# A change to a kernel

A Trainium2 kernel in raw Bass. Each change is traced through the code before it is run; then its result is given, and at the end why.

## The inputs

From the reference program:

~~~python
D_MODEL = 1024
BATCH = 1
SEQ = 1024
DEPTH = 1
D_MIX = D_MODEL
D_A = D_MIX // 2
D_B = D_MIX - D_A
HEAD_DIM = 64
N_GROUPS_A = D_A // HEAD_DIM
N_GROUPS_B = D_B // HEAD_DIM
K_SHORT = 3
K_CONFORMER = 31
K_FFN = 3
D_FF = 2816
D_IN = 3 * D_A + 2 * D_B
RMS_EPS = 1e-6
LN_EPS = 1e-5
DEPTH_2 = 2
N_A = DEPTH_2 // 2
N_B = DEPTH_2 - N_A
EXPAND = 2
A_WIDTH = EXPAND * D_MODEL
POOL_WINDOWS = (2, 4, 8, 16)
N_POOL_GROUPS = len(POOL_WINDOWS)
GROUP_WIDTH = A_WIDTH // N_POOL_GROUPS
N_HEADS = D_MODEL // HEAD_DIM
N_KV_HEADS = max(1, N_HEADS // 8)
GQA_GROUPS = N_HEADS // N_KV_HEADS
B_WIDTH = N_HEADS * HEAD_DIM
WINDOW = 128
BLOCK = 128
N_BUCKETS = 32
MAX_DISTANCE = 128
EPS = 1e-6
NEG_INF = -1e30
_drawn_inputs = setup_inputs
def setup_inputs(seed=0):
    out = dict(first_inputs(seed))
    for name, value in second_inputs(seed + 1).items():
        if name != "x":
            out[name + "_2"] = value
    return out
def setup_inputs(seed=0):
    import zlib
    import numpy as np
    out = dict(_drawn_inputs(seed))
    spreads = {}
    factors = {'conv_b_b': 4.085,
     'ln_b_b': 7.492,
     'norm_g_2': 4.152,
     'ada_b_2': 3.799,
     'a_scale_2': 3.038,
     'kv_norm_g_2': 8.0,
     'kv_ada_b_2': 8.0,
     'b_sinks_2': 64.0,
     'rel_bias_2': 3.25}
    for name, (base, spread) in spreads.items():
        noise = np.random.default_rng([zlib.crc32(name.encode()), seed]).standard_normal(out[name].shape)
        drawn = base * np.exp(spread * noise) if base else spread * noise
        out[name] = __import__('jax').numpy.asarray(drawn.astype(out[name].dtype))
    for name, factor in factors.items():
        out[name] = (out[name] * factor).astype(out[name].dtype)
    return out
~~~

## The kernel

This version passes the check below. Parts that the changes do not touch are left out, as marked.

~~~python
import math
from contextlib import ExitStack
import concourse.bass as bass
from concourse import mybir
P = 128
D = 1024
S = 1024
HALF = S // 2
KT = D // P
DM = 512
MT = DM // P
DFF = 2816
# ... lines 13 to 16 left out
HEADS, HD = 16, 64
BLOCK = 128
# ... lines 19 to 22 left out
VEC = {}
# ... lines 24 to 27 left out
    VEC[_name] = _at
    _at += _n
NVEC = _at
# ... lines 31 to 40 left out
FFN_SLAB, POOL_SLAB, ATT_SLAB = 28, 94, 150
# ... lines 42 to 44 left out
OUT_TILE = 16 + 24
# ... lines 46 to 49 left out
Z_TILE = Q_TILE + 16
# ... lines 51 to 99 left out
def build(nc, x_in, vec_in, slab_in, ada_in, c_in, rel_in, sink_in, row_scratch, skew_scratch, out):
    f32, f32r = mybir.dt.float32, mybir.dt.float32r
    ACT, ALU, AX = mybir.ActivationFunctionType, mybir.AluOpType, mybir.AxisListType
    root = ExitStack()
    with root:
        def sb(scope, name, shape, dt=f32):
            return scope.enter_context(nc.sbuf_tensor(name, shape, dt))
        def sem(name):
            return root.enter_context(nc.semaphore(name))
        X = sb(root, "stream", [P, KT, S])
        HH = sb(root, "norm_hi", [P, KT, S], f32r)
        HL = sb(root, "norm_lo", [P, KT, S], f32r)
        WH = [sb(root, f"w_hi{n}", [P, 1024], f32r) for n in range(6)]
        WL = [sb(root, f"w_lo{n}", [P, 1024], f32r) for n in range(6)]
        RAW = [sb(root, f"w_raw{n}", [P, 1024]) for n in range(2)]
        vec = sb(root, "vec", [P, NVEC])
        ones = sb(root, "ones", [P, P])
# ... lines 117 to 120 left out
        eps = sb(root, "eps", [P, 3])
        zero = sb(root, "zero", [P, 1])
        scrap = sb(root, "scrap", [P, 1])
        sinks = sb(root, "sinks", [P, HEADS])
        top = sb(root, "top", [P, 4, 4])
        neg_top = sb(root, "neg_top", [P, 4, 4])
# ... lines 127 to 132 stand in the diff
            UB = [sb(s, f"glu{n}", [P, 1056]) for n in range(5)]
            rel = sb(s, "rel", [HEADS, BUCKETS])
            by_distance = sb(s, "by_distance", [HEADS, RLEN])
        with ExitStack() as s:
            FYH = sb(s, "ffn_y_hi", [P, 3, S], f32r)
# ... lines 138 to 144 stand in the diff
            SZ = sb(s, "pool_gate", [P, 2, S])
            GYH = sb(s, "pool_y_hi", [P, 2, S], f32r)
            GYL = sb(s, "pool_y_lo", [P, 2, S], f32r)
            T = [sb(s, f"temp{n}", [P, 1044]) for n in range(3)]
        with ExitStack() as s:
            Q = sb(s, "q_then_o", [P, KT, S])
            KD = [sb(s, f"keys{n}", [P, S]) for n in range(2)]
# ... lines 152 to 158 stand in the diff
        V = [w[:, :].rearrange("p (b c) -> p b c", b=NB) for w in (WH[2], WL[2])]
        PT = [w[:, :].rearrange("p (k h q) -> p k (h q)", k=2, h=4) for w in (WH[3], WL[3])]
        VT = PB[0][:, :, :].rearrange("p a b -> p (a b)")
        psum = root.enter_context(nc.psum_tensor("psum", [P, 8, 512], f32))
        bank = [psum[:, n, :] for n in range(8)]
        ACC = psum[:, 6:8, :].rearrange("p a b -> p (a b)")
# ... lines 165 to 172 left out
        tiles = sem("tiles")
        act_read, dve_read = sem("act_read"), sem("dve_read")
        dve_step = sem("dve_step")
        mix_square, mix_summed = sem("mix_square"), sem("mix_summed")
# ... lines 177 to 183 stand in the diff
        prod_done, my_done, my_hi, my_lo = sem("prod_done"), sem("my_done"), sem("my_hi"), sem("my_lo")
        ln_sum, ln_centred, ln_square, ln_added, ln_var, ln_root, ln_rstd, ln_scaled, ln_silu = (
            sem(n) for n in ("ln_sum", "ln_centred", "ln_square", "ln_added", "ln_var", "ln_root", "ln_rstd",
# ... lines 187 to 192 left out
        v_turned, v_hi, v_split, ident_zero, ident_done = (
            sem(n) for n in ("v_turned", "v_hi", "v_split", "ident_zero", "ident_done"))
# ... lines 195 to 197 left out
        az_done, ay_hi, ay_lo, out_done = sem("az_done"), sem("ay_hi"), sem("ay_lo"), sem("out_done")
        def hs(half):
            return slice(HALF * half, HALF * half + HALF)
        def body(t, half=None):
            return t[:, 16:16 + S] if half is None else t[:, 16 + HALF * half:16 + HALF * half + HALF]
        def slot(n):
            return body(T[(n % 4) // 2], n % 2)
        def v(name, n=0):
            return vec[:, VEC[name] + n:VEC[name] + n + 1]
        MIX, FFN, FIN1, POOL, KV, ATT, FIN2 = range(7)
        SUMS_BEFORE = {FFN: 0, FIN1: 1, KV: 2, FIN2: 3}
        STATS_BEFORE = {MIX: 0, FFN: 1, POOL: 2, FIN1: 3, KV: 4, FIN2: 5}
        APPLIED_BEFORE = {MIX: 0, FFN: 16, FIN1: 32, POOL: 32, KV: 48, ATT: 64, FIN2: 80}
        def squares(n, m):
# ... lines 212 to 218 stand in the diff
        def chunks(u, chunk=0):
            return sum(2 - first_chunk(w) for w in range(u)) + max(0, chunk - first_chunk(u))
# ... lines 221 to 227 stand in the diff
            if n == FFN:
                return v("ffn_g", k)
            if n == FIN1:
                return v("fin1_g", k)
            if n == FIN2:
                return v("fin2_g", k)
            at = KT * {POOL: 0, KV: 1, ATT: 2}[n] + k
            return gains[:, at:at + 1]
# ... lines 236 to 271 left out
        def _(gp):
# ... lines 273 to 284 left out
            def lows(first, last):
                for g in range(first, last):
                    lower(g, g, SLAB_PLACE[g])
# ... lines 288 to 290 left out
            def sums(n, free=None, first=0, last=16):
                if free:
                    gp.wait_ge(*free)
                base = SUMS_BEFORE[n]
                for m in range(first, last):
                    half, k = divmod(m, 8)
                    dst = sum_place(n, half)
                    if k == 0:
                        continue
                    gp.wait_ge(square_done, 16 * base + m + 1)
                    if k > 1:
# ... lines 302 to 307 stand in the diff
                    gp.wait_ge(my_done, 2 * j)
                else:
                    gp.wait_ge(norm_done, 16)
                for half in range(2):
                    gp.wait_ge(act_read, 16 + 6 * j + 3 + half)
# ... lines 313 to 318 stand in the diff
                                            MYH[j // 2][:, j % 2, hs(half)].bitcast(f32), ALU.subtract).then_inc(my_lo, 1)
            for half in range(2):
                dst = body(T[2], half)
                for j in range(1, MT):
                    gp.wait_ge(ln_square, MT * half + j + 1)
# ... lines 324 to 330 stand in the diff
            lows(POOL_SLAB, POOL_SLAB + 2)
            sums(FIN1, (f_lo, FT + 1))
            lows(POOL_SLAB + 2, POOL_SLAB + 6)
# ... lines 334 to 346 stand in the diff
                gp.wait_ge(inv_done, u + 1)
                nc.gpsimd.tensor_tensor(PB[u % 4][:, :, lo:], PB[u % 4][:, :, lo:],
                                        total[:, u % 4, :].unsqueeze(2).to_broadcast([P, 4, 2 * BLOCK - lo]),
                                        ALU.mult).then_inc(normed, 1)
                if u in (8, 16):
                    g = ATT_SLAB + 12 + u // 8
# ... lines 353 to 362 stand in the diff
        def _(pe):
            def products(dst, terms):
                for n, (wh, wl, xh, xl) in enumerate(terms):
# ... lines 366 to 369 left out
            def stat(n, half):
                if n == MIX:
                    for k in range(KT):
                        pe.wait_ge(mix_square, 8 * half + k + 1)
# ... lines 374 to 385 stand in the diff
                    cols = slice(P * k, P * k + P)
                    terms.append((WH[place][:, cols], WL[place][:, cols], HH[:, k, hs(half)], HL[:, k, hs(half)]))
                products(bank[t % 4] if at is None else at, terms).then_inc(tiles, 1)
# ... lines 389 to 394 left out
            def gated_pair(t, g, norm, before=()):
                pe.wait_ge(slab_ready, g + 2)
                place = SLAB_PLACE[g]
                for half in range(2):
# ... lines 399 to 408 stand in the diff
                        for n in range(2):
                            dst, wh, wl = bank[(t + 2 * half + n) % 4], WH[place + n][:, cols], WL[place + n][:, cols]
                            nc.tensor.matmul(dst, wh, xh, start=k == 0, stop=False)
# ... lines 412 to 425 left out
            def down_job(t, g, place, own_base, before, yh, yl, norm=None, between=None):
                pe.wait_ge(slab_ready, g + 2)
                for j in range(16):
# ... lines 429 to 436 stand in the diff
                                                  yh[:, r, hs(half)], yl[:, r, hs(half)]) for r in range(2)]
                             ).then_inc(tiles, 1)
# ... lines 439 to 443 left out
            for n in range(6):
                pair_job(16 + 4 * n, 8 + 2 * n, SLAB_PLACE[8 + 2 * n], 16 + 4 * n, [(act_read, 16 + 4 * n)],
# ... lines 446 to 462 stand in the diff
                    pe.wait_ge(my_lo, 4 * n + (4 if n < 2 else 2 + 2 * (m // 8)))
            for n in range(4):
                down_job(OUT_TILE + 16 * n, 20 + 2 * n, SLAB_PLACE[20 + 2 * n], 16 * n,
# ... lines 466 to 502 left out
            def pool_turn(i, first_turn=False, last_turn=False):
                g, a, d = POOL_SLAB + 14 * i, 128 + 16 * i, 240 + 40 * i
                def input_slab(n, j, reader, count):
                    pe.wait_ge(slab_ready, g + n + 1)
                    for half in range(2):
                        pe.wait_ge(reader, count + half)
# ... lines 509 to 519 stand in the diff
# ... lines 520 to 538 left out
                def down(n, j, first):
                    pe.wait_ge(slab_ready, g + n + 2)
                    place = SLAB_PLACE[POOL_SLAB + n]
                    for m in range(16):
# ... lines 543 to 550 stand in the diff
                            pe.wait_ge(dve_read, d + (4 if first else 24) + m - 3)
                        cols = slice(P * e, P * e + P)
                        products(bank[(j + m) % 4], [(WH[place + r][:, cols], WL[place + r][:, cols],
# ... lines 554 to 649 left out
            for j in range(32):
                half, n, e = j // 16, j // 8 % 2, j % 8
                if j in (0, 8):
                    pe.wait_ge(ay_lo, 6 + 2 * n)
# ... lines 654 to 659 stand in the diff
                products(bank[(t + j) % 4], [(WH[place + r][:, cols], WL[place + r][:, cols],
# ... lines 661 to 666 stand in the diff
            def weight_hi(g, at, place, refill):
                if refill is not None:
                    act.wait_ge(tiles, refill)
                act.wait_ge(raw_ready[at % 2], 8 * (g - at % 2) + 16)
                nc.scalar.copy(WH[place][:, :], RAW[at % 2][:, :]).then_inc(w_hi_done, 1)
            def weight_his(first, last):
                for g in range(first, last):
                    weight_hi(g, g, SLAB_PLACE[g], refill_after(g) if g >= 6 else None)
            def square(n, m):
# ... lines 676 to 683 left out
                at = 14 * SUMS_BEFORE[n] + 7 * half
                if k >= 2:
# ... lines 686 to 700 stand in the diff
                loads[0] += 1
# ... lines 702 to 711 stand in the diff
                if shift(n, k) is None:
                    nc.scalar.copy(HH[:, k, hs(half)], piece(n, m)).then_inc(hi_done, 1)
                else:
                    nc.scalar.activation(HH[:, k, hs(half)], piece(n, m), ACT.Identity, bias=shift(n, k)
                                         ).then_inc(hi_done, 1)
            def norm_after_down(n, reads):
                for m in range(16):
# ... lines 719 to 724 left out
# ... lines 725 to 732 stand in the diff
                act.wait_ge(tiles, count + 1)
                nc.scalar.activation(dst, bank[b], func, scale=scale).then_inc(act_read, 1)
# ... lines 735 to 783 left out
            for half in range(2):
                for j in range(MT):
# ... lines 786 to 788 left out
                    else:
                        act.wait_ge(ln_added, max(j, 1))
# ... lines 791 to 802 stand in the diff
                act.wait_ge(ln_silu, m + 1)
                nc.scalar.copy(MYH[j // 2][:, j % 2, hs(half)], c).then_inc(my_hi, 1)
            norm_after_down(FFN, 48)
# ... lines 806 to 850 left out
            for half in range(2):
                act.wait_ge(f_mul, FT + half)
                act.wait_ge(tiles, POOL_TILE - 32 + 8 * half + 8)
                nc.scalar.copy(FYH[:, 2, hs(half)], bank[6 + half]).then_inc(f_hi, 1)
            weight_his(POOL_SLAB, POOL_SLAB + 2)
# ... lines 856 to 869 stand in the diff
            for half in range(2):
                mean_root(FIN1, half)
            act.wait_ge(lo_done, APPLIED_BEFORE[POOL] + 16)
# ... lines 873 to 993 left out
            for m in range(16):
# ... lines 995 to 998 left out
# ... lines 999 to 1009 stand in the diff
            def step(ins):
                steps[0] += 1
                ins.then_inc(dve_step, 1)
# ... lines 1013 to 1039 stand in the diff
                dve.wait_ge(hi_done, APPLIED_BEFORE[n] + m + 1)
                src = piece(n, m)
                if shift(n, k) is None:
                    ins = nc.vector.tensor_tensor(HL[:, k, hs(half)], src, HH[:, k, hs(half)].bitcast(f32), ALU.subtract)
                else:
                    ins = nc.vector.scalar_tensor_tensor(HL[:, k, hs(half)], src, shift(n, k),
                                                         HH[:, k, hs(half)].bitcast(f32), ALU.add, ALU.subtract)
                ins.then_inc(lo_done, 1)
            def apply(n, first=0):
# ... lines 1049 to 1078 stand in the diff
                for j in range(16):
                    half, e = divmod(j, 8)
                    dve.wait_ge(tiles, t + j + 1)
                    part = X[:, e, hs(half)]
# ... lines 1083 to 1144 left out
            for j in range(MT):
                conv_taps(*turns[3 * j:3 * j + 2])
                conv_taps(*turns[3 * j + 1:3 * j + 3])
# ... lines 1148 to 1155 stand in the diff
                    dve.wait_ge(act_read, 16 + 6 * j + 5 + half)
                    y = body(T[0], half)
                    nc.vector.tensor_tensor(y, y, body(T[1], half), ALU.mult).then_inc(my_done, 1)
# ... lines 1159 to 1162 left out
            def add_out(n, behind=None):
                if n:
                    dve.wait_ge(dve_read, 16 * n)
                for m in range(16):
                    half, e = divmod(m, 8)
                    dve.wait_ge(tiles, OUT_TILE + 16 * n + m + 1)
                    part = X[:, e, hs(half)]
                    nc.vector.tensor_tensor(part, bank[(OUT_TILE + m) % 4], part, ALU.add).then_inc(dve_read, 1)
                    if behind:
                        behind(m)
            def centre(m):
                half, j = divmod(m, MT)
                dve.wait_ge(ln_sum, half + 1)
                c = body(UB[(j + 4) % 5], half)
# ... lines 1177 to 1189 stand in the diff
                nc.vector.tensor_tensor(MYL[j // 2][:, j % 2, hs(half)], body(UB[(j + 4) % 5], half),
                                        MYH[j // 2][:, j % 2, hs(half)].bitcast(f32), ALU.subtract).then_inc(my_lo, 1)
# ... lines 1192 to 1222 stand in the diff
                    dve.wait_ge(f_lo, f)
                dve.wait_ge(act_read, a + (2 if last else 3))
                ins = nc.vector.tensor_scalar(ACC, T[0][:, 15:15 + S], taps(0), None, ALU.mult)
# ... lines 1226 to 1280 left out
            nc.vector.tensor_tensor(gains[:, 0:KT], gains[:, 0:KT], vec[:, VEC["fin1_g"]:VEC["fin1_g"] + KT], ALU.mult
                                    ).then_inc(gains_done, 1)
# ... lines 1283 to 1297 left out
            last_low(1)
# ... lines 1299 to 1331 stand in the diff
                for n in range(4):
# ... lines 1333 to 1350 left out
                                            ALU.subtract).then_inc(p_done, 1)
# ... lines 1352 to 1360 stand in the diff
# ... lines 1361 to 1377 left out
                if g == GROUPS - 1:
# ... lines 1379 to 1385 stand in the diff
                dve.wait_ge(v_hi, n + 1)
# ... lines 1387 to 1444 left out
            for j in range(32):
# ... lines 1446 to 1448 left out
                dve.wait_ge(tiles, first + j + 1)
                part = X[:, e, hs(half)]
                nc.vector.scalar_tensor_tensor(part, bank[(first + j) % 4], mods[:, GATE1 + e:GATE1 + e + 1], part,
# ... lines 1452 to 1464 stand in the diff
# ... lines 1465 to 1471 left out
    def columns(a):
        return np.asarray(a).reshape(-1, P).T
# ... lines 1474 to 1514 left out
    vec = np.concatenate([columns(norm_mix_g), taps(np.asarray(conv_a_w)[0]), taps(np.asarray(conv_b_w)[0]),
                          columns(conv_b_b), columns(ln_b_g), columns(ln_b_b), columns(norm_ffn_g),
                          taps(np.asarray(conv_ffn_w)[0]), columns(norm_final_g), columns(norm_g_2),
                          columns(ada_b_2), columns(kv_ada_b_2), columns(a_scale_2), columns(kv_norm_g_2),
                          columns(final_g_2)], axis=1)
# ... lines 1520 to 1540 left out
~~~

## The check

Each version is built for the chip and then run in the instruction-level simulator with its race detector on. The run must end, and the outputs must be finite and agree with the reference within bounds. A version can fail by a data race, a semaphore race, a deadlock, NaN or inf, wrong values, a read of memory that it has not written, or a refusal by the build. The simulator fills memory that was never written with NaN and refuses most reads of bytes that still belong to an earlier tile.

## Change 1, to the kernel above

~~~diff
--- before.py
+++ after.py
@@ -127,6 +127,9 @@
         sink_gap = sb(root, "sink_gap", [P, 4, 4])
         sink_exp = sb(root, "sink_exp", [P, 4, 4])
         total = sb(root, "total", [P, 4, 4])
+        ident = sb(root, "ident", [P, P])
+        stat_col = sb(root, "stat_column", [P, 2, 4])
+        gain_sq = sb(root, "fin1_gain_squared", [P, KT])
         with ExitStack() as s:
             MYH = [sb(s, f"mix_y_hi{n}", [P, 2, S], f32r) for n in range(2)]
             MYL = [sb(s, f"mix_y_lo{n}", [P, 2, S], f32r) for n in range(2)]
@@ -138,7 +141,7 @@
             FYL = sb(s, "ffn_y_lo", [P, 3, S], f32r)
             ADA = sb(s, "ada_raw", [P, 6, 1024])
             c_act = sb(s, "c_act", [P, D])
-            SQ_GAINED, SUM_PLAIN = ADA[:, 4, :], ADA[:, 5, :]
+            SUM_PLAIN = ADA[:, 5, :]
         with ExitStack() as s:
             PH = sb(s, "pooled_hi", [P, 4, S], f32r)
             PL = sb(s, "pooled_lo", [P, 4, S], f32r)
@@ -152,7 +155,6 @@
             with ExitStack() as s2:
                 BIAS = sb(s2, "bias", [P, 8, 2 * BLOCK])
                 PB = [sb(s2, f"probs{n}", [P, 4, 2 * BLOCK]) for n in range(4)]
-                ident = sb(s2, "ident", [P, P])
             AYH = sb(s, "att_y_hi", [P, 2, S], f32r)
             AYL = sb(s, "att_y_lo", [P, 2, S], f32r)
             AZ = sb(s, "att_gate", [P, 2, S])
@@ -177,7 +179,9 @@
         square_done, sum_done, stat_done, root_done, rstd_done = (
             sem(n) for n in ("square_done", "sum_done", "stat_done", "root_done", "rstd_done"))
         table_loaded = sem("table_loaded")
-        gained_square, gained_sum, sums_joined = (sem(n) for n in ("gained_square", "gained_sum", "sums_joined"))
+        gained_sum, squared_gain = sem("gained_sum"), sem("squared_gain")
+        spread_done, rstd_copied = sem("spread_done"), sem("rstd_copied")
+        taps_done, ln_pre, ln_spread = sem("taps_done"), sem("ln_pre"), sem("ln_spread")
         norm_done, hi_done, lo_done = sem("norm_done"), sem("hi_done"), sem("lo_done")
         stream_normed, pool_normed, stream_gained = sem("stream_normed"), sem("pool_normed"), sem("stream_gained")
         glu_done, conv_done, first_tap = sem("glu_done"), sem("conv_done"), sem("first_tap")
@@ -212,7 +216,7 @@
             return body(T[0], m % 2)
         def mix_squares(m):
             return body(UB[(m % 8) // 2], m % 2)
-        POOL_FROM = 13
+        POOL_FROM = 14
         LN_ORDER = [(half, 2 * pair + e) for pair in range(MT // 2) for half in range(2) for e in range(2)]
         def first_chunk(u):
             return 1 if (u % 16) // 2 == 0 else 0
@@ -221,7 +225,13 @@
         def sum_place(n, half):
             return SUM_PLAIN[:, hs(half)] if n == FIN1 else body(T[2], half)
         def piece(n, m):
-            return body(T[1], m % 2) if n != ATT and m < 8 else slot(m)
+            if n != MIX:
+                return bank[6 + m % 2]
+            return body(T[1], m % 2) if m < 8 else slot(m)
+        def stat_bank(n, half):
+            return bank[(6 if n == FIN1 else 4) + half]
+        def spreads(n, half):
+            return 2 * STATS_BEFORE[n] - 2 + half + 1
         def gain(n, k):
             if n == MIX:
                 return v("mix_g", k)
@@ -302,6 +312,10 @@
                         gp.wait_ge(sum_done, 14 * base + 7 * half + k - 1)
                     nc.gpsimd.tensor_tensor(dst, squares(n, m - 1) if k == 1 else dst, squares(n, m), ALU.add
                                             ).then_inc(sum_done, 1)
+            nc.gpsimd.memset(ident[:, :], 1.0).then_inc(ident_zero, 1)
+            gp.wait_ge(ident_zero, 1)
+            nc.gpsimd.affine_select(out=ident[:, :], in_=ident[:, :], compare_op=ALU.is_equal, fill=0.0, base=0,
+                                    pattern=[[-1, P]], channel_multiplier=1).then_inc(ident_done, 1)
             lows(0, 14)
             for j in range(MT):
                 if j:
@@ -313,6 +327,16 @@
                     nc.gpsimd.tensor_tensor(body(T[2], half), body(T[0], half), body(T[1], half), ALU.mult
                                             ).then_inc(prod_done, 1)
                 lows(14 + 3 * j, 17 + 3 * j)
+                if j == MT - 1:
+                    gp.wait_ge(taps_done, MT)
+                    for n in range(1, MT):
+                        gp.wait_ge(conv_done, n + 1)
+                        for half in range(2):
+                            part = body(T[2], half)
+                            if n > 1:
+                                gp.wait_ge(ln_pre, 2 * n - 3 + half)
+                            nc.gpsimd.tensor_tensor(part, body(UB[4], half) if n == 1 else part,
+                                                    body(UB[(n + 4) % 5], half), ALU.add).then_inc(ln_pre, 1)
                 for half in range(2):
                     gp.wait_ge(my_hi, 2 * j + half + 1)
                     nc.gpsimd.tensor_tensor(MYL[j // 2][:, j % 2, hs(half)], body(T[0], half),
@@ -324,7 +348,9 @@
                     if j > 1:
                         gp.wait_ge(ln_added, 3 * half + j - 1)
                     nc.gpsimd.tensor_tensor(dst, slot(0) if j == 1 else dst, slot(j), ALU.add).then_inc(ln_added, 1)
-            lows(26, FFN_SLAB + 6)
+            lows(26, FFN_SLAB + 2)
+            sums(FFN)
+            lows(FFN_SLAB + 2, FFN_SLAB + 6)
             with gp.Fori(0, FFN_LOOPS) as i:
                 for n in range(FFN_SLAB + 6, FFN_SLAB + 12):
                     lower(n + 6 * i, n, SLAB_PLACE[n])
@@ -334,13 +360,10 @@
             with gp.Fori(0, GROUPS - 1) as i:
                 for n in range(POOL_SLAB + 6, POOL_SLAB + 20):
                     lower(n + 14 * i, n, SLAB_PLACE[n])
-            lows(ATT_SLAB - 8, ATT_SLAB + 8)
+            lows(ATT_SLAB - 8, ATT_SLAB + 2)
+            sums(KV)
+            lows(ATT_SLAB + 2, ATT_SLAB + 8)
             straight(ATT_SLAB + 8, ATT_SLAB + 9)
-            gp.wait_ge(lo_done, APPLIED_BEFORE[ATT] + 16)
-            nc.gpsimd.memset(ident[:, :], 1.0).then_inc(ident_zero, 1)
-            gp.wait_ge(ident_zero, 1)
-            nc.gpsimd.affine_select(out=ident[:, :], in_=ident[:, :], compare_op=ALU.is_equal, fill=0.0, base=0,
-                                    pattern=[[-1, P]], channel_multiplier=1).then_inc(ident_done, 1)
             straight(ATT_SLAB + 9, ATT_SLAB + 13)
             for u in range(32):
                 lo = BLOCK if (u % 16) // 2 == 0 else 0
@@ -353,10 +376,10 @@
                     straight(g, g + 1)
             gp.wait_ge(mixed, 32)
             straight(ATT_SLAB + 15, NSLAB)
-            sums(FIN2, (az_done, 8), last=8)
+            sums(FIN2, (az_done, 8), last=15)
             for m in range(POOL_FROM, 16):
                 gp.wait_ge(stream_gained, m - POOL_FROM + 1)
-                gp.wait_ge(rstd_done, 2 * STATS_BEFORE[FIN2] + 2)
+                gp.wait_ge(rstd_copied, 1)
                 part = X[:, m - 8, hs(1)]
                 nc.gpsimd.tensor_tensor(part, part, body(T[2], 1), ALU.mult).then_inc(pool_normed, 1)
         @block.tensor
@@ -374,12 +397,33 @@
                         nc.tensor.matmul(bank[4 + half], ones[:, :], mix_squares(8 * half + k), start=k == 0,
                                          stop=k == KT - 1).then_inc(mix_summed if k < KT - 1 else stat_done, 1)
                     return
-                if n == POOL:
-                    pe.wait_ge(sums_joined, half + 1)
+                sums = 14 * SUMS_BEFORE[FIN1 if n == POOL else n] + 7 * half + 7
+                if n == FIN2 and half:
+                    pe.wait_ge(sum_done, sums - 1)
+                    pe.wait_ge(square_done, 16 * SUMS_BEFORE[FIN2] + 16)
+                    terms = [(sum_place(n, half), ones), (squares(n, 15), ones)]
+                elif n == POOL:
+                    pe.wait_ge(sum_done, sums)
+                    pe.wait_ge(gained_sum, 8 * half + 8)
+                    terms = [(body(T[2], half), ones), (SUM_PLAIN[:, hs(half)], eps)]
                 else:
-                    pe.wait_ge(sum_done, 14 * SUMS_BEFORE[n] + 7 * half + 7)
-                nc.tensor.matmul(bank[(6 if n == FIN1 else 4) + half], ones[:, :], sum_place(n, half), start=True, stop=True
-                                 ).then_inc(stat_done, 1)
+                    pe.wait_ge(sum_done, sums)
+                    terms = [(sum_place(n, half), ones)]
+                columns(stat_bank(n, half), terms).then_inc(stat_done, 1)
+            def columns(dst, terms):
+                for b in range(4):
+                    for n, (summed, weight) in enumerate(terms):
+                        last = nc.tensor.matmul(dst[:, b:b + 1], summed[:, P * b:P * b + P], weight[:, 0:1],
+                                                start=n == 0, stop=n == len(terms) - 1)
+                return last
+            def across(dst, half):
+                for b in range(4):
+                    last = nc.tensor.matmul(dst[:, P * b:P * b + P], stat_col[:, half, b:b + 1].to_broadcast([P, P]),
+                                            ident[:, :], start=True, stop=True)
+                return last
+            def spread(n, half):
+                pe.wait_ge(rstd_done, 2 * STATS_BEFORE[n] + half + 1)
+                across(stat_bank(n, half), half).then_inc(spread_done, 1)
             def slab_tile(t, place, half, at=None):
                 terms = []
                 for k in range(KT):
@@ -399,10 +443,13 @@
                     for reader, count in before:
                         pe.wait_ge(reader, count - 2 + 2 * half)
                     for k in range(KT):
-                        if half == 0 and k == 3 and norm != ATT:
+                        if half == 0 and norm == MIX and k == 3:
                             stat(norm, 1)
-                        if half == 0 and norm == POOL and k in (5, 6):
-                            stat(FIN1, k - 5)
+                        if half == 0 and norm not in (MIX, ATT):
+                            if k == 4:
+                                stat(norm, 1)
+                            if k == 7:
+                                spread(norm, 1)
                         pe.wait_ge(lo_done, APPLIED_BEFORE[norm] + 8 * half + k + 1)
                         cols = slice(P * k, P * k + P)
                         xh, xl = HH[:, k, hs(half)], HL[:, k, hs(half)]
@@ -429,8 +476,10 @@
                     half, e = divmod(j, 8)
                     if between:
                         between(j)
-                    if norm is not None and j == (13 if norm == POOL else 10):
+                    if norm is not None and j == 11:
                         stat(norm, 0)
+                    if norm is not None and j == 13:
+                        spread(norm, 0)
                     freed(j, dve_read, own_base, before)
                     cols = slice(P * e, P * e + P)
                     products(bank[(t + j) % 4], [(WH[place + r][:, cols], WL[place + r][:, cols],
@@ -446,17 +495,19 @@
                          crossed=False)
             def ln_sums(n, m):
                 if (n, m) == (0, 4):
-                    pe.wait_ge(conv_done, MT)
                     for half in range(2):
-                        for j in range(MT):
-                            last = nc.tensor.matmul(bank[4 + half], ones[:, :], body(UB[(j + 4) % 5], half),
-                                                    start=j == 0, stop=j == MT - 1)
-                        last.then_inc(ln_sum, 1)
-                if (n, m) in ((0, 12), (1, 2)):
+                        pe.wait_ge(ln_pre, 2 * MT - 3 + half)
+                        nc.tensor.matmul(bank[4 + half], ones[:, :], body(T[2], half), start=True, stop=True
+                                         ).then_inc(ln_sum, 1)
+                if (n, m) in ((0, 11), (0, 15)):
+                    half = m // 15
+                    pe.wait_ge(ln_added, 3 * half + 3)
+                    columns(bank[4 + half], [(body(T[2], half), ones)]).then_inc(ln_var, 1)
+                if (n, m) in ((0, 14), (1, 2)):
                     half = n
-                    pe.wait_ge(ln_added, 3 * half + 3)
-                    nc.tensor.matmul(bank[4 + half], ones[:, :], body(T[2], half), start=True, stop=True
-                                     ).then_inc(ln_var, 1)
+                    pe.wait_ge(ident_done, 1)
+                    pe.wait_ge(ln_rstd, half + 1)
+                    across(bank[4 + half], half).then_inc(ln_spread, 1)
             def out_between(n, m):
                 ln_sums(n, m)
                 if m % 8 == 0:
@@ -509,11 +560,15 @@
                         slab_tile(j + half, SLAB_PLACE[POOL_SLAB + n], half)
                 if first_turn:
                     gated_pair(0, g, POOL, [(dve_read, d)])
+                    for half in range(2):
+                        stat(FIN1, half)
                     pe.wait_ge(slab_ready, g + 3)
                     for half in range(2):
                         pe.wait_ge(act_read, a + 1 + 2 * half)
                         slab_tile(4 + half, SLAB_PLACE[POOL_SLAB + 2], half)
                     input_slab(3, 6, act_read, a + 3)
+                    for half in range(2):
+                        spread(FIN1, half)
                 else:
                     for n in range(4):
                         if n < 2:
@@ -543,8 +598,10 @@
                         half, e = divmod(m, 8)
                         if e == 0:
                             pe.wait_ge(gy_lo, 8 * i + (0 if first else 4) + 2 * half + 2)
-                        if last_turn and not first and m == 10:
+                        if last_turn and not first and m == 11:
                             stat(KV, 0)
+                        if last_turn and not first and m == 13:
+                            spread(KV, 0)
                         if first and m < 4:
                             pe.wait_ge(act_read, a + 16 - 3 + m)
                         else:
@@ -654,6 +711,8 @@
                     pe.wait_ge(slab_ready, g + 2 * n + 2)
                 if j == 19:
                     stat(FIN2, 0)
+                if j == 21:
+                    spread(FIN2, 0)
                 freed(j, dve_read, d, before)
                 place, cols = SLAB_PLACE[g + 2 * n], slice(P * e, P * e + P)
                 yh, yl = ((AYH, AYL), (HH, HL))[n]
@@ -661,6 +720,8 @@
                                               yh[:, r, hs(half)], yl[:, r, hs(half)]) for r in range(2)]
                          ).then_inc(tiles, 1)
             stat(FIN2, 1)
+            spread(FIN2, 1)
+            across(bank[7], 1).then_inc(spread_done, 1)
         @block.scalar
         def _(act):
             loads = [0]
@@ -686,15 +747,9 @@
                     act.wait_ge(sum_done, at + k - 2 + (1 if k == 2 else 0))
                 elif half == 1:
                     act.wait_ge(sum_done, at + k - 1)
+                if n == FIN1 and m >= 2:
+                    act.wait_ge(gained_sum, m - 1)
                 nc.scalar.activation(squares(n, m), X[:, k, hs(half)], ACT.Square).then_inc(square_done, 1)
-            def square_gained(m):
-                half, k = divmod(m, 8)
-                if k >= 2:
-                    act.wait_ge(gained_sum, 7 * half + k - 2 + (1 if k == 2 else 0))
-                elif half == 1:
-                    act.wait_ge(gained_sum, k + 6)
-                nc.scalar.activation(SQ_GAINED[:, hs(m % 2)], X[:, k, hs(half)], ACT.Square, scale=gain(FIN1, k)
-                                     ).then_inc(gained_square, 1)
             def load_roots():
                 act.wait_ge(setup_done, 1)
                 nc.scalar.activation(scrap[:, :], eps[:, 0:1], ACT.Sqrt).then_inc(table_loaded, 1)
@@ -702,10 +757,12 @@
                 act.wait_ge(table_loaded, loads[0])
             def mean_root(n, half):
                 act.wait_ge(stat_done, 2 * STATS_BEFORE[n] + half + 1)
-                dst = sum_place(n, half)
                 bias = eps[:, 2:3] if n == POOL else eps[:, 0:1]
-                nc.scalar.activation(dst, bank[(6 if n == FIN1 else 4) + half], ACT.Sqrt, bias=bias, scale=1.0 / D
-                                     ).then_inc(root_done, 1)
+                if n == MIX:
+                    dst, src = sum_place(n, half), bank[4 + half]
+                else:
+                    dst, src = stat_col[:, half, :], stat_bank(n, half)[:, 0:4]
+                nc.scalar.activation(dst, src, ACT.Sqrt, bias=bias, scale=1.0 / D).then_inc(root_done, 1)
             def hi(n, m):
                 half, k = divmod(m, 8)
                 act.wait_ge(norm_done, APPLIED_BEFORE[n] + m + 1)
@@ -725,8 +782,9 @@
                     if m >= 11:
                         hi(n, m - 11)
                 hi(n, 5)
+                hi(n, 6)
                 mean_root(n, 1)
-                for m in range(6, 16):
+                for m in range(7, 16):
                     hi(n, m)
             def read_tile(t, dst, func=ACT.Copy, scale=1.0):
                 count, b = t if isinstance(t, tuple) else (t, t % 4)
@@ -791,12 +849,13 @@
                     nc.scalar.activation(slot(j), body(UB[(j + 4) % 5], half), ACT.Square).then_inc(ln_square, 1)
             for half in range(2):
                 act.wait_ge(ln_var, half + 1)
-                nc.scalar.activation(body(T[2], half), bank[4 + half], ACT.Sqrt, bias=eps[:, 1:2], scale=1.0 / DM
-                                     ).then_inc(ln_root, 1)
+                nc.scalar.activation(stat_col[:, half, :], bank[4 + half][:, 0:4], ACT.Sqrt, bias=eps[:, 1:2],
+                                     scale=1.0 / DM).then_inc(ln_root, 1)
             for m, (half, j) in enumerate(LN_ORDER):
-                if m % 4 == 0:
-                    act.wait_ge(tiles, OUT_TILE + 16 * (1 + j // 2))
-                    weight_his(26 + 2 * (m // 4), 28 + 2 * (m // 4))
+                if m % 2 == 0:
+                    act.wait_ge(tiles, OUT_TILE + (16, 16, 24, 32)[m // 2])
+                if m in (0, 6):
+                    weight_his(26 + 2 * (m // 6), 28 + 2 * (m // 6))
                 c = body(UB[(j + 4) % 5], half)
                 act.wait_ge(ln_scaled, m + 1)
                 nc.scalar.activation(c, c, ACT.Silu, bias=v("ln_b", j), scale=v("ln_g", j)).then_inc(ln_silu, 1)
@@ -856,14 +915,15 @@
             for m in range(16):
                 act.wait_ge(dve_read, 224 + m + 1)
                 square(FIN1, m)
-                square_gained(m)
                 if m == 2:
                     load_roots()
-                if m == 11:
+                if m == 9:
                     mean_root(POOL, 0)
-            for m in range(16):
+                if m >= 14:
+                    hi(POOL, m - 14)
+            for m in range(2, 16):
                 hi(POOL, m)
-                if m == 5:
+                if m == 6:
                     mean_root(POOL, 1)
                 if m in (7, 9):
                     weight_his(POOL_SLAB + m - 5, POOL_SLAB + m - 3)
@@ -999,11 +1059,15 @@
                 if m == 7:
                     mean_root(FIN2, 0)
             act.wait_ge(square_done, 16 * SUMS_BEFORE[FIN2] + 16)
-            for m in range(POOL_FROM, 16):
+            def last_gain(m):
                 part = X[:, m - 8, hs(1)]
                 nc.scalar.activation(part, part, ACT.Identity, bias=zero[:, :], scale=gain(FIN2, m - 8)
                                      ).then_inc(stream_gained, 1)
+            last_gain(14)
             mean_root(FIN2, 1)
+            last_gain(15)
+            act.wait_ge(spread_done, spreads(FIN2, 1) + 1)
+            nc.scalar.copy(body(T[2], 1), bank[7]).then_inc(rstd_copied, 1)
         @block.vector
         def _(dve):
             steps = [0]
@@ -1013,27 +1077,20 @@
                 dve.wait_ge(dve_step, steps[0])
             def rstd(n, half):
                 dve.wait_ge(root_done, 2 * STATS_BEFORE[n] + half + 1)
-                dst = sum_place(n, half)
+                dst = sum_place(n, half) if n == MIX else stat_col[:, half, :]
                 nc.vector.reciprocal(dst, dst).then_inc(rstd_done, 1)
-            def add_square(n, m):
-                half, k = divmod(m, 8)
-                if k == 0:
-                    return
-                dst = body(T[2], half)
-                dve.wait_ge(square_done, 16 * SUMS_BEFORE[n] + m + 1)
-                if k > 1:
-                    dve.wait_ge(sum_done, 14 * SUMS_BEFORE[n] + 7 * half + k - 1)
-                nc.vector.tensor_tensor(dst, squares(n, m - 1) if k == 1 else dst, squares(n, m), ALU.add
-                                        ).then_inc(sum_done, 1)
             def scaled(n, m):
                 half, k = divmod(m, 8)
-                if k == 0:
-                    dve.wait_ge(rstd_done, 2 * STATS_BEFORE[KV if n == ATT else n] + half + 1)
-                if n == ATT or m >= 10:
+                if k == 0 and n == MIX:
+                    dve.wait_ge(rstd_done, half + 1)
+                elif k == 0:
+                    dve.wait_ge(spread_done, spreads(KV if n == ATT else n, half))
+                if n == MIX and m >= 10:
                     dve.wait_ge(lo_done, APPLIED_BEFORE[n] + m - 3)
-                elif 2 <= m < 8:
+                elif (2 <= m < 8) if n == MIX else (m >= 2 or n == ATT):
                     dve.wait_ge(lo_done, APPLIED_BEFORE[n] + m - 1)
-                nc.vector.scalar_tensor_tensor(piece(n, m), X[:, k, hs(half)], gain(n, k), body(T[2], half),
+                nc.vector.scalar_tensor_tensor(piece(n, m), X[:, k, hs(half)], gain(n, k),
+                                               body(T[2], half) if n == MIX else bank[4 + half],
                                                ALU.mult, ALU.mult).then_inc(norm_done, 1)
             def low(n, m):
                 half, k = divmod(m, 8)
@@ -1049,30 +1106,29 @@
                 for m in range(first, 16):
                     if m == 8 and n != ATT:
                         low(n, 7)
-                        rstd(n, 1)
+                        if n == MIX:
+                            rstd(n, 1)
                         scaled(n, 8)
                         continue
                     scaled(n, m)
+                    if m == 7 and n not in (MIX, ATT):
+                        rstd(n, 1)
                     if m:
                         low(n, m - 1)
                 low(n, 15)
             def apply_early(n, j):
-                if 2 <= j <= 8:
-                    add_square(n, j - 1)
                 if j == 10:
                     rstd(n, 0)
                 if j >= 11:
                     scaled(n, j - 11)
                 if j >= 12:
                     low(n, j - 12)
-                if j >= 10:
-                    add_square(n, j - 1)
             def norm_stream(n, m):
                 half, k = divmod(m, 8)
                 if k == 0:
-                    dve.wait_ge(rstd_done, 2 * STATS_BEFORE[n] + half + 1)
+                    dve.wait_ge(spread_done, spreads(n, half))
                 part = X[:, k, hs(half)]
-                r = sum_place(n, half)
+                r = stat_bank(n, half)
                 nc.vector.scalar_tensor_tensor(part, part, gain(n, k), r, ALU.mult, ALU.mult).then_inc(stream_normed, 1)
             def add_down(t, b0, d, gate=None, behind=None):
                 dve.wait_ge(dve_read, d)
@@ -1148,8 +1204,9 @@
                 dve.wait_ge(first_tap, j + 1)
                 step(nc.vector.scalar_tensor_tensor(body(T[0]), T[2][:, 16:16 + S], v("conv_a", 3 * j + 1), body(T[0]),
                                                     ALU.mult, ALU.add))
-                step(nc.vector.scalar_tensor_tensor(body(T[0]), T[2][:, 17:17 + S], v("conv_a", 3 * j + 2), body(T[0]),
-                                                    ALU.mult, ALU.add))
+                nc.vector.scalar_tensor_tensor(body(T[0]), T[2][:, 17:17 + S], v("conv_a", 3 * j + 2), body(T[0]),
+                                               ALU.mult, ALU.add).then_inc(taps_done, 1)
+                dve.wait_ge(taps_done, j + 1)
                 if j == MT - 1:
                     conv_taps(*turns[3 * j + 2:3 * j + 4])
                 for half in range(2):
@@ -1177,13 +1234,13 @@
                 nc.vector.scalar_tensor_tensor(c, bank[4 + half], -1.0 / DM, c, ALU.mult, ALU.add).then_inc(ln_centred, 1)
             def ln_rstds(half):
                 dve.wait_ge(ln_root, half + 1)
-                nc.vector.reciprocal(body(T[2], half), body(T[2], half)).then_inc(ln_rstd, 1)
+                nc.vector.reciprocal(stat_col[:, half, :], stat_col[:, half, :]).then_inc(ln_rstd, 1)
             def ln_scale(m):
                 half, j = LN_ORDER[m]
-                dve.wait_ge(ln_rstd, half + 1)
+                dve.wait_ge(ln_spread, half + 1)
                 dve.wait_ge(ln_centred, 2 * MT)
                 c = body(UB[(j + 4) % 5], half)
-                nc.vector.tensor_tensor(c, c, body(T[2], half), ALU.mult).then_inc(ln_scaled, 1)
+                nc.vector.tensor_tensor(c, c, bank[4 + half], ALU.mult).then_inc(ln_scaled, 1)
             def ln_low(m):
                 half, j = LN_ORDER[m]
                 dve.wait_ge(my_hi, 8 + m + 1)
@@ -1192,31 +1249,27 @@
             def behind_first(m):
                 if 4 <= m < 12:
                     centre(m - 4)
+                elif m == 12:
+                    ln_rstds(0)
             def behind_second(m):
-                if m == 1:
-                    ln_rstds(0)
-                elif m == 2:
-                    ln_scale(0)
-                    ln_scale(1)
-                elif m == 4:
+                if m == 0:
                     ln_rstds(1)
-                elif m in (6, 7):
-                    ln_low(m - 6)
-                elif m in (8, 9):
-                    ln_scale(m - 6)
-                elif m in (11, 12):
-                    ln_low(m - 9)
-                elif m > 12:
-                    ln_scale(m - 9)
+                elif m in (1, 2, 3):
+                    ln_scale(m - 1)
+                elif m in (4, 6, 8, 10):
+                    ln_low((m - 4) // 2)
+                elif m in (5, 7, 9, 11, 13):
+                    ln_scale(3 + (m - 5) // 2)
+                elif m > 13:
+                    ln_low(m - 10)
+            def behind_third(m):
+                if m in (1, 2):
+                    ln_low(m + 5)
             add_out(0, behind_first)
             add_out(1, behind_second)
-            ln_scale(7)
-            for m in range(4, 8):
-                ln_low(m)
-            add_out(2)
+            add_out(2, behind_third)
             dve.wait_ge(ln_scaled, 2 * MT)
             add_out(3, lambda m: apply_early(FFN, m))
-            add_square(FFN, 15)
             apply(FFN, 5)
             def ffn_conv(f, a, first_step, taps, free=True, last=False):
                 if free:
@@ -1299,33 +1352,31 @@
             dve.wait_ge(f_lo, FT + 1)
             def add_gained(m):
                 half, k = divmod(m, 8)
-                dst = body(T[2], half)
-                if k:
-                    dve.wait_ge(gained_square, m + 1)
-                    if k > 1:
-                        dve.wait_ge(gained_sum, 7 * half + k - 1)
-                    nc.vector.tensor_tensor(dst, SQ_GAINED[:, hs(0)] if k == 1 else dst, SQ_GAINED[:, hs(m % 2)], ALU.add
-                                            ).then_inc(gained_sum, 1)
-            def join_sums(half):
-                dve.wait_ge(gained_sum, 7 * half + 7)
-                dve.wait_ge(sum_done, 14 * SUMS_BEFORE[FIN1] + 7 * half + 7)
-                nc.vector.scalar_tensor_tensor(body(T[2], half), SUM_PLAIN[:, hs(half)], 1e-6, body(T[2], half),
-                                               ALU.mult, ALU.add).then_inc(sums_joined, 1)
+                acc = bank[4 + half]
+                dve.wait_ge(square_done, 16 * SUMS_BEFORE[FIN1] + m + 1)
+                g2 = gain_sq[:, k:k + 1]
+                if k == 0:
+                    ins = nc.vector.tensor_scalar(acc, squares(FIN1, m), g2, None, ALU.mult)
+                else:
+                    dve.wait_ge(gained_sum, m)
+                    ins = nc.vector.scalar_tensor_tensor(body(T[2], half) if k == KT - 1 else acc, squares(FIN1, m), g2, acc,
+                                                         ALU.mult, ALU.add)
+                ins.then_inc(gained_sum, 1)
             def behind_last(j):
-                if j >= 2:
-                    add_gained(j - 2)
+                if j:
+                    add_gained(j - 1)
                 if j == 10:
-                    join_sums(0)
-                if j == 14:
                     rstd(POOL, 0)
+                if j >= 13:
+                    scaled(POOL, j - 13)
+                if j >= 14:
+                    low(POOL, j - 14)
+            g1 = vec[:, VEC["fin1_g"]:VEC["fin1_g"] + KT]
+            nc.vector.tensor_tensor(gain_sq[:, :], g1, g1, ALU.mult).then_inc(squared_gain, 1)
+            dve.wait_ge(squared_gain, 1)
             add_down(POOL_TILE - 16, POOL_TILE, 224, behind=behind_last)
-            scaled(POOL, 0)
-            add_gained(14)
-            scaled(POOL, 1)
-            low(POOL, 0)
             add_gained(15)
-            join_sums(1)
-            apply(POOL, 2)
+            apply(POOL, 3)
             for g in range(GROUPS):
                 w = POOL_WINDOWS[g]
                 t, a, d = POOL_TILE + 56 * g, 128 + 16 * g, 240 + 40 * g
@@ -1352,9 +1403,10 @@
                     dve.wait_ge(p_hi, 4 * g + n + 1)
                     nc.vector.tensor_tensor(PL[:, n, :], body(T[1]), PH[:, n, :].bitcast(f32), ALU.subtract
                                             ).then_inc(p_lo, 1)
-                    if g == 0 and n < 2:
-                        rstd(FIN1, n)
-                    elif g == 0:
+                    if g == 0 and n == 0:
+                        for half in range(2):
+                            rstd(FIN1, half)
+                    elif g == 0 and n > 1:
                         for m in range(8 * (n - 2), 8 * (n - 2) + 8):
                             norm_stream(FIN1, m)
                 def group_y(first, t0, gates_read, d0):
@@ -1379,7 +1431,6 @@
                     dve.wait_ge(gy_lo, 8 * GROUPS)
                 add_down(t + 40, 0, d + 24, GATE0,
                          behind=(lambda j: apply_early(KV, j)) if g == GROUPS - 1 else None)
-            add_square(KV, 15)
             apply(KV, 5)
             apply(ATT)
             for n in range(2):
@@ -1452,13 +1503,8 @@
                                                ALU.mult, ALU.add).then_inc(dve_read, 1)
                 if j == 19:
                     rstd(FIN2, 0)
-                if 20 <= j < 24:
-                    norm_stream(FIN2, j - 20)
-                if j > 24:
-                    add_square(FIN2, j - 17)
-            add_square(FIN2, 15)
-            for m in range(4, 8):
-                norm_stream(FIN2, m)
+                if 21 <= j < 29:
+                    norm_stream(FIN2, j - 21)
             rstd(FIN2, 1)
             for m in range(8, POOL_FROM):
                 norm_stream(FIN2, m)
~~~

### Trace

1. Hunks in order.
   - Root gains `ident` (512 B), `stat_col` (32 B) and `gain_sq` (32 B). `SQ_GAINED` goes, and the scoped `ident` goes.
   - New semaphores: `squared_gain`, `spread_done`, `rstd_copied`, `taps_done`, `ln_pre`, `ln_spread`. `POOL_FROM` is 14.
   - `piece` moves to banks 6/7 for every norm but MIX. `stat_bank` and `spreads` are new.
   - Pool: ident is built first; it makes the `ln_pre` sums on T[2]; it takes `sums(FFN)` and `sums(KV)`; FIN2 runs to m=14.
   - PE: `columns`, `across`, `spread`, and new stat positions.
   - ACT: roots go into `stat_col`; square guards, earlier `hi(POOL)`, `last_gain` and a bank 7 copy.
   - DVE: scales read PSUM, gained sums use banks 4/5, and the LN order changes.

2. Space. The large root buffers X, HH, HL, WH, WL and RAW take 155648 B. The pool scope with T at its top takes 57344 + 12528 B. `ones` is 512 and `vec` about 1.3 KB, for roughly 226.8 KB; the small tensors add under 1 KB, and the change adds 576 B. The active limit is 229376 B. Lines 117 to 120 are left out, so the total cannot be formed exactly; by this estimate some hundreds of bytes remain. This is a residual risk.

3. Is the transposed statistic right? `columns` uses `summed[:, P*b:P*b+P]` as stationary and one column of `ones` as moving, so dst[q,b] is the sum over partitions for position 128b+q. `across` has stationary stat[k] broadcast and moving identity, so out[m,n] = stat[n]. Both operands are fp32 in SBUF and the output stays in one bank. Each `start` clears the bank's bits, but the groups close one after another, so no open partial is lost. For POOL the second term has weight `eps[:,0:1]`, the column that also serves as the RMS bias, replacing the factor 1e-6.

4. Who writes ident first? Pool writes it before `lows(0, 14)`. PE waits `ident_done` at (0,14), before every later `spread`. The root placement removes the overlay that the dropped `lo_done` wait guarded.

5. `ln_pre`: n=1 gives 1,2; n=2 waits 1,2 and gives 3,4; n=3 waits 3,4 and gives 5,6. PE waits 2*4-3+half = 5,6. T[2] is overwritten only after `taps_done` 4, so the last taps have read it. Pool next overwrites T[2] through `ln_square`, which needs `ln_centred`, which needs `ln_sum`. That is ordered.

6. LN circular waits?
   - PE (0,11) waits `ln_added` 3, needing centre(3) at DVE m=7. PE (0,14) waits `ln_rstd` 1 at DVE m=12; tile 12 is already issued.
   - ACT must finish all eight squares first; centre(7) is at m=11. PE (0,15) needs `ln_added` 6, also from m=11.
   - DVE second m=0 does `ln_rstds(1)`, fed by (0,15). `ln_scale(2)` at m=3 needs `ln_spread` 2, issued at (1,2).
   - MYH reuse: ACT waits OUT_TILE + 16, 16, 24, 32, matching MYH[0] both halves, then MYH[1] half 0 and half 1. `ln_low(4)` at m=14 needs only tile 24; `ln_low(6)` sits in round three, after tile 32. PE's `down_job` with n=3 needs `my_lo` 14 and 16, supplied by lows 4 to 7. No cycle.

7. Does Pool reach `sums(FFN)`? It first lowers 28 and 29, whose high parts ACT writes at LN m=6, before `norm_after_down`. For KV, slabs 150 and 151 come first. The ACT lines are left out; the old `stat(KV, 1)` inside the gated pair would also have stood behind `slab_ready`.

8. FFN early norm.
   - PE j=11 does the stat, and DVE j=10 waits the root; tile 10 is out.
   - DVE j=11 `scaled(0)` waits for the spread at PE j=13. Tiles 11 and 12 need reads of tiles 7 and 8 only, so PE reaches 13.
   - In `apply`, m=7 scales then takes `rstd(1)`. ACT does hi(6) and then the root; PE's stat at k=4 needs only four lows. The spread at k=7 follows low(6) and precedes scaled(8). It runs.

9. Bank pieces. `scaled(m)` writes bank 6+m%2 after `lo_done` base+m-1, so low(m-2) has finished, and its hi before it. ACT hi(m-1) reads the other bank. For ATT m=0 the wait is 63 and for m=1 it is 64: KV's lows 14 and 15. PSUM operands are fp32 and each VectorE instruction has one PSUM tensor input.

10. POOL gained sums.
   - m=0: square 0 → bank 4, `gained_sum` 1. m=7: writes T[2], count 8. m=15: count 16. PE waits 8 and 16.
   - ACT square m waits `gained_sum` m-1, which frees m-2's half of T[0]; Pool's own reads are guarded by `sum_done`.
   - DVE j=10 waits the root from ACT m=9; square(9) needs count 8, made at j=8. DVE j=14 low(0) needs hi(0) after square(14), needing 13, made at j=13. DVE j=15 low(1) needs square(15), needing 14, made at j=14. The order closes.

11. FIN1. `stat(FIN1)` writes banks 6/7 after the gated pair waited all 16 POOL lows. ACT's root needs no tile read first, because the pair fills four separate banks. Both rstds come at n=0, the spread follows slab 3, and `norm_stream` comes at n=2 and n=3. SUM_PLAIN overlays GYH, but its last reader is now this early stat. Other users of banks 6/7 in the left-out pool lines cannot be seen.

12. `stat_col` reuse: each new root waits a `stat_done` that PE raises after the previous spread, and the Trainium skill's TensorE page says matmuls complete in program order. Spread counts are FFN 1,2; POOL 3,4; FIN1 5,6; KV 7,8; FIN2 9,10 and the extra 11.

13. FIN2. Pool's sums to m=14 give 13; PE waits `sums - 1` and all squares, then adds square 15 from T[0]. `spreads(FIN2, 1) + 1` is 11, the bank 7 copy. ACT copies it into T[2] after PE has read T[2]. Pool waits `rstd_copied`, so it never touches PSUM. DVE takes X pieces 8 to 13 and Pool 14 and 15, disjoint. The output DMA's count is left out; it may depend on `POOL_FROM`.

14. Removed steps: four fewer `dve_step` increments, with `steps[0]` dropping equally. The `first_step` argument's value is not printed.

15. Weighing: no printed line yields a fault. Residual risks are the space margin and unseen constants. The riskiest access is DVE writing bank 6/7 while ACT reads pieces, closed by the `lo_done` wait in `scaled`. The forecast is a pass.

Verdict before the run: it passes the check (chance of passing: 77 in 100).

### Result

The version passed the check.

## Why change 1 passed

A near version failed with a data race:

~~~text
PsumBankConflict: PSUM bank conflict (core 0): Activation READ(psum) and the earlier DVE READ(psum) both use PSUM bank 5, partitions 0-31, and nothing orders them: the earlier instruction is DVE instruction #1619 and engine Activation is only synchronized with DVE instructions through #1613.
[cut]
~~~

From that version to this one:

~~~diff
--- before.py
+++ after.py
@@ -722,4 +722,5 @@
             stat(FIN2, 1)
             spread(FIN2, 1)
+            across(bank[7], 1).then_inc(spread_done, 1)
         @block.scalar
         def _(act):
@@ -1066,6 +1067,6 @@
             mean_root(FIN2, 1)
             last_gain(15)
-            act.wait_ge(spread_done, spreads(FIN2, 1))
-            nc.scalar.copy(body(T[2], 1), bank[5]).then_inc(rstd_copied, 1)
+            act.wait_ge(spread_done, spreads(FIN2, 1) + 1)
+            nc.scalar.copy(body(T[2], 1), bank[7]).then_inc(rstd_copied, 1)
         @block.vector
         def _(dve):
~~~

The weakest place is the end of FIN2. `stat_bank(FIN2, 1)` is bank 5. VectorE reads it six times, in `norm_stream(FIN2, m)` for m = 8 to 13. ScalarE must copy the same spread values into `body(T[2], 1)`, because Pool cannot read PSUM. Nothing orders those six reads with the copy.

The second `across(bank[7], 1).then_inc(spread_done, 1)` keeps it right. ScalarE waits `spreads(FIN2, 1) + 1` = 11 and copies `bank[7]`, while VectorE waits only for 10 and reads bank 5.

The near version waited for 10 and copied `bank[5]`. Its message names an Activation read and a DVE read of bank 5, both reads. The DVE instruction is #1619, while ScalarE was synchronized only through #1613. The six-instruction gap fits the six `norm_stream` reads; that match is likely, since the message does not quote the lines.

The deciding rule is in both the message and the Trainium skill's PSUM page: two engines may not touch one bank and quadrant unordered, even when both only read. That page reports the collision error for such read pairs on trn2.

Pool then multiplies pieces 14 and 15 from T[2] after `gp.wait_ge(rstd_copied, 1)`.

The trace in hindsight. Step 13 came closest to deciding the case. It gives count 11 and "the bank 7 copy", but never asks why bank 5 could not be copied, so the real hazard went untested. The closing step ranked the `piece` banks as riskiest instead.

Step 2 is false in its sum, "roughly 226.8 KB". 155648 + 57344 + 12528 + 512 + about 1300 is about 227.3 thousand bytes. The pass settles the space doubt.

Steps 2, 7, 11, 13 and 14 rested partly on left-out lines: the small tensors, the ScalarE weight order, other users of banks 6 and 7, the output DMA's count, and the value of `first_step`. The pass settles these for the simulator only.

To carry over. When a change puts a statistic in PSUM and two engines then read it, check that their reads are ordered or in different banks, since two unordered reads of one bank and quadrant also conflict.
